# A change to a kernel

A Trainium2 kernel in Tile. Each change is traced through the code before it is run; then its result is given, and at the end why.

## The inputs

From the reference program:

~~~python
D_MODEL = 1024
BATCH = 1
SEQ = 256
DEPTH = 2
HEAD_DIM = 64
ATTN_Q_HEADS = 8
ATTN_KV_HEADS = 2
ATTN_GROUP = ATTN_Q_HEADS // ATTN_KV_HEADS
WINDOW = 128
ATTN_BLOCK = 128
ROPE_THETA = 10000.0
ATTN_WIDTH = ATTN_Q_HEADS * HEAD_DIM
KV_WIDTH = ATTN_KV_HEADS * HEAD_DIM
CONV_WIDTH = D_MODEL // 2
SHORT_CONV_K = 3
HY_SPLITS = (ATTN_WIDTH, KV_WIDTH, KV_WIDTH, CONV_WIDTH, CONV_WIDTH, CONV_WIDTH)
HY_IN_WIDTH = sum(HY_SPLITS)
HY_OUT_WIDTH = ATTN_WIDTH + CONV_WIDTH
GLA_HEADS = 4
GLA_KEY_DIM = D_MODEL // 2
GLA_VAL_DIM = D_MODEL
GLA_DK = GLA_KEY_DIM // GLA_HEADS
GLA_DV = GLA_VAL_DIM // GLA_HEADS
GLA_GATE_RANK = 16
GLA_GATE_NORMALIZER = 16.0
GLA_CHUNK = 64
GLA_SPLITS = (GLA_KEY_DIM, GLA_KEY_DIM, GLA_VAL_DIM, GLA_GATE_RANK, GLA_VAL_DIM)
GLA_IN_WIDTH = sum(GLA_SPLITS)
D_FF = 2816
FFN_CONV_K = 3
PLE_DIM = 256
MAX_POS_OFFSET = 1024
N_EVEN = (DEPTH + 1) // 2
N_ODD = DEPTH // 2
RMS_EPS = 1e-6
DEPTH_2 = 1
EPS = 1e-6
ROPE_THETA_2 = 500000.0
def setup_inputs(seed=0):
    out = dict(first_inputs(seed))
    for name, value in second_inputs(seed + 1).items():
        if name != "x":
            out[name + "_2"] = value
    return out
def setup_inputs(seed=0):
    import zlib
    import numpy as np
    out = dict(_drawn_inputs(seed))
    spreads = {}
    factors = {'ple_norm': 3.802,
     'hy_q_norm': 5.43,
     'hy_k_norm': 5.438,
     'hy_sinks': 4.496,
     'gla_gate_bias': 2.855,
     'norm_mix_g_2': 4.108,
     'da_lambda_2': 6.858,
     'da_subln_g_2': 8.0,
     'gate_bias_2': 8.0,
     'norm_mem_g_2': 8.0,
     'mem_kv_norm_g_2': 8.0,
     'norm_ffn_g_2': 28.064,
     'final_norm_g_2': 8.063}
    for name, (base, spread) in spreads.items():
        noise = np.random.default_rng([zlib.crc32(name.encode()), seed]).standard_normal(out[name].shape)
        drawn = base * np.exp(spread * noise) if base else spread * noise
        out[name] = __import__('jax').numpy.asarray(drawn.astype(out[name].dtype))
    for name, factor in factors.items():
        out[name] = (out[name] * factor).astype(out[name].dtype)
    return out
~~~

## The kernel

This version passes the check below. Parts that the changes do not touch are left out, as marked.

~~~python
import numpy as np
from contextlib import ExitStack
import concourse.bass as bass
from concourse import mybir
F32 = mybir.dt.float32
F32R = mybir.dt.float32r
BF16 = mybir.dt.bfloat16
I32 = mybir.dt.int32
U32 = mybir.dt.uint32
AF = mybir.ActivationFunctionType
OP = mybir.AluOpType
AX = mybir.AxisListType
PSUM = bass.MemoryType.PSUM
T = 256
AHEAD = 2
D = 1024
KD = 8
# ... lines 18 to 31 left out
    return np.take(w, order, axis=axis)
# ... lines 33 to 70 left out
def _pack_weights(inp):
# ... lines 72 to 83 left out
    def block(key):
# ... lines 85 to 152 left out
NSMALL = _n
# ... lines 154 to 181 left out
def _constants():
# ... lines 183 to 188 left out
    p1 = np.zeros((128, 128))
    p2 = np.zeros((128, 128))
# ... lines 191 to 204 left out
    c["wmask"] = np.concatenate([np.where(k > q, 0.0, NEG), np.where(k <= q, 0.0, NEG)], axis=1)
    gm = []
    for half in (32, 16, 8, 4, 2, 1):
        b = 2 * half
        gm.append((i[:, None] // b == i[None, :] // b) & (i[:, None] % b < half) & (i[None, :] % b >= half))
    gm.append(np.eye(128) > 0)
    c["gla"] = np.concatenate([g * 1.0 for g in gm], axis=1)
    a = np.concatenate([c[n] for n, _ in _CONST], axis=1).astype(np.float32)
    b = np.concatenate([c[n] for n, _ in _CONST2], axis=1).astype(np.float32)
    return np.ascontiguousarray(a), np.ascontiguousarray(b)
def _pack(inp):
# ... lines 216 to 222 left out
    return {
        "wts": _pack_weights(inp),
        "pu": np.ascontiguousarray(f["peer_u_2"][0]),
        "pv": np.ascontiguousarray(f["peer_v_2"][0]),
        "small": _pack_small(inp),
# ... lines 228 to 231 left out
        "p": np.concatenate([fm(f["p"][0, 0]), fm(f["p"][1, 0])], axis=1),
        "pos": np.concatenate([f["positions"], f["positions_2"]], axis=0),
        "glr": np.ascontiguousarray(glr.reshape(8, 128, 16).transpose(1, 0, 2).reshape(128, 128)),
        "gup": np.ascontiguousarray(f["gla_w_gate_up"][0]),
        "ggb": np.ascontiguousarray(f["gla_gate_bias"]),
        "ixw": np.ascontiguousarray(w2[:, 2880:2888].reshape(8, 128, 8).transpose(1, 0, 2).reshape(128, 64)),
        "lam": np.ascontiguousarray(f["da_lambda_2"].reshape(1, 256)),
        "keys": np.ascontiguousarray(keys.transpose(1, 3, 0, 2).reshape(128, 1024)),
    }
class _Kernel:
# ... lines 242 to 248 stand in the diff
        self.uid += 1
        return f"{s}_{self.uid}"
    def weight_pools(self, stack, raw_bufs, hl_bufs, side="left"):
        raw = stack.enter_context(self.tc.tile_pool(name=self.name("wraw"), bufs=raw_bufs, side=side))
        hl = stack.enter_context(self.tc.tile_pool(name=self.name("whl"), bufs=hl_bufs, side=side))
        self.wraw = self.wraw + [raw] * raw_bufs
# ... lines 255 to 261 stand in the diff
        nc = self.nc
        for i in range(len(self.parted), min(self.wi + n, len(self.plan))):
            if len(self.raw) == i:
                self.fetch()
            pool = self.whl[i % len(self.whl)]
# ... lines 267 to 273 stand in the diff
        i = self.wi
        assert self.plan[i] == key, (self.plan[i], key)
        self.ahead(1)
        self.wi += 1
        return self.parted[i]
    def start(self, gen):
        if next(gen, self) is not self:
            self.tasks.append(gen)
    def tick(self):
        for g in list(self.tasks):
            if next(g, self) is self:
                self.tasks.remove(g)
    def drain(self):
        while self.tasks:
            self.tick()
    def act(self, out, in_, func, **kw):
        nc, tc = self.nc, self.tc
        group = _SETS[func]
        nosync = mybir.DependencyInfo(mybir.DependencyClass.NoSync, mybir.DependencyReason.DATA)
        if group != self.act_set:
            ld = nc.scalar.add_instruction(
                mybir.InstLoadActFuncSet(name=nc.get_next_instruction_name(), act_func_set_id=group, ins=[], outs=[]))
            for name in self.act_users:
                tc.add_manual_dep(ld.ins, name, nosync, reason="tables in use")
            self.act_set, self.act_load, self.act_users = group, ld, []
        r = nc.scalar.activation(out, in_, func, **kw)
        tc.add_manual_dep(r.ins, self.act_load.ins.name, nosync, reason="tables loaded")
        self.act_users.append(r.ins.name)
        return r
    def mm3(self, ps, wh, wl, xh, xl, first, last):
        mm = self.nc.tensor.matmul
        mm(ps, lhsT=wh, rhs=xh, start=first, stop=False, skip_group_check=True)
        mm(ps, lhsT=wh, rhs=xl, start=False, stop=False, skip_group_check=True)
        mm(ps, lhsT=wl, rhs=xh, start=False, stop=last, skip_group_check=True)
    def mmps(self, shape=(128, 256), tag="mm"):
        return self.psum_mm.tile(list(shape), F32, tag=tag, name=self.name("mm"))
    def accps(self, shape=(128, 2, 256)):
        return self.psum_acc.tile(list(shape), F32, tag="acc", name=self.name("acc"))
    def nblock(self, xh, xl, *key):
        wh, wl = self.wblock(*key)
        ps = self.mmps()
# ... lines 315 to 323 left out
        ps = [self.mmps() for _ in range(n)]
# ... lines 325 to 349 left out
    def sm(self, key, j=0, w=1):
# ... lines 351 to 363 left out
        self.act(out, ps, AF.Ln, scale=1.0 / n, bias=self.eps[: out.shape[0]])
        self.act(out, out, AF.Exp, scale=-0.5)
    def bcast_rstd(self, pool, ssq, ones, n, tag="rstd", out=None):
        ps = self.psum_sm.tile([128, T], F32, tag="sm", name=self.name("st"))
        self.nc.tensor.matmul(ps, lhsT=ones, rhs=ssq, start=True, stop=True)
        r = pool.tile([128, T], F32, tag=tag, name=self.name("rs")) if out is None else out
# ... lines 370 to 372 left out
        ps = self.accps((128, 2))
        for tt in range(2):
            self.nc.tensor.matmul(ps[:, tt : tt + 1], lhsT=ssq[:, tt * 128 : tt * 128 + 128],
                                  rhs=self.ones[:, 0:1], start=True, stop=True)
        r = pool.tile([128, 2], F32, tag="rcol", name=self.name("rc"))
        self.rstd(r, ps[:, 0:2], D)
        return r
    def prep_tile(self, x, n, gain, ssq, xh, xl, eng=None):
# ... lines 381 to 386 left out
        return [pool.tile([128, KD, T], F32R, tag=t, name=self.name(t)) for t in ("xh", "xl")]
    def begin_norm(self, which=None):
        if which is not None:
            self.cur = which
        self.nrm = self.sets[self.cur]
        self.ssq = self.nrm.tile([128, T], F32, tag="ssq", name=self.name("ssq"))
        self.rs = self.nrm.tile([128, T], F32, tag="rstd", name=self.name("rs"))
        self.xh, self.xl = self.parts(self.nrm)
    def end_norm(self):
        self.due = self.nrm, self.ssq, self.rs
    def finish_norm(self):
        if self.due:
            pool, ssq, rs = self.due
# ... lines 400 to 412 left out
        nc.vector.tensor_scalar(ang, r, self.sm(freq), None, op0=OP.mult)
# ... lines 414 to 426 left out
        ps = self.accps((128, T))
        nc.tensor.matmul(ps, lhsT=perm, rhs=x, start=True, stop=True)
# ... lines 429 to 433 left out
    def softmax(self, pool, ps, nh, K, scale, sink=None, normalise=True):
# ... lines 435 to 437 left out
        nc.vector.tensor_reduce(mx, ps, axis=AX.X, op=OP.max)
# ... lines 439 to 447 left out
        for h in range(nh):
            self.act(e[:, h], ps[:, h], AF.Exp, bias=mx[:, h : h + 1], scale=scale,
                                 accum_out=sm_[:, h : h + 1])
# ... lines 451 to 460 left out
        ps = self.accps((128, 4, 128))
# ... lines 462 to 467 left out
    def pair_attention(self, p1, pool, q, k, v, masks, oh, ol, scale, sinks=None):
# ... lines 469 to 471 left out
        def scores(b):
            tt, g, js = banks[b]
            n, K, rows = len(js), 128 * (tt + 1), slice(64 * g, 64 * g + 64)
# ... lines 475 to 484 left out
        def turn(b):
            tt, g, js = banks[b]
            blocks = [e[b][:, i, kt * 128 : kt * 128 + 128] for i in range(len(js)) for kt in range(tt + 1)]
            pT[b] = self.transpose_bank(p1, blocks, f"pT{b}")
        def values(j):
            po = self.accps((128, T))
            for g in range(2):
                rows = slice(64 * g, 64 * g + 64)
                nc.tensor.matmul(po[rows, 0:128], lhsT=v[:, 0, rows], rhs=pT[g][:, j],
                                 start=True, stop=True, skip_group_check=True)
                p = pT[2 + 2 * (j // 2) + g]
                for kt in range(2):
                    nc.tensor.matmul(po[rows, 128:256], lhsT=v[:, kt, rows], rhs=p[:, 2 * (j % 2) + kt],
                                     start=kt == 0, stop=kt == 1, skip_group_check=True)
            self.split(oh[:, j], ol[:, j], po)
# ... lines 500 to 510 left out
    def run(self):
        nc, tc, ctx = self.nc, self.tc, self.ctx
        A = self.A
        cp = ctx.enter_context(tc.tile_pool(name="const", bufs=1))
# ... lines 515 to 524 left out
        self.last = cp.tile([128, 16], F32, name="lastg")
# ... lines 526 to 528 left out
        self.ident, self.ones, self.iota = c1[:, 0:128], c1[:, 128:256], c1[:, 256:384]
        with ExitStack() as s1:
            c2p = s1.enter_context(tc.tile_pool(name="const2", bufs=1))
            self.sets = [set_a, s1.enter_context(tc.tile_pool(name="nrmb", bufs=1))]
            self.small = c2p.tile([128, NSMALL], F32, name="small")
# ... lines 534 to 580 left out
    def done(self, s):
# ... lines 582 to 585 left out
    def hy_stage(self):
        nc, tc = self.nc, self.tc
        with tc.tile_pool(name="hy1", bufs=1) as p1, tc.tile_pool(name="hy2", bufs=2) as p2, \
                tc.tile_pool(name="hy4", bufs=4) as p4:
# ... lines 590 to 643 left out
            acc = self.acc4()
# ... lines 645 to 668 left out
    def ffn_stage(self, l, next_gain):
        nc, tc = self.nc, self.tc
        with tc.tile_pool(name="ff1", bufs=1) as p1, tc.tile_pool(name="ff2", bufs=4) as p2:
# ... lines 672 to 674 left out
            acc = None
# ... lines 676 to 714 left out
        with tc.tile_pool(name="pl2", bufs=3) as p2:
# ... lines 716 to 726 left out
    def gla_stage(self):
        nc, tc = self.nc, self.tc
        with tc.tile_pool(name="gl1", bufs=1) as p1:
# ... lines 730 to 734 left out
            with tc.tile_pool(name="gl0", bufs=1) as p0, tc.tile_pool(name="gl02", bufs=2) as p02:
# ... lines 736 to 747 left out
            with tc.tile_pool(name="gl3", bufs=1) as p3, tc.tile_pool(name="gl2", bufs=2) as p2:
# ... lines 749 to 780 left out
        xh, xl, rs = self.xh, self.xl, self.rs
# ... lines 782 to 790 left out
        ps = self.accps((128, T))
# ... lines 792 to 798 left out
        for tt in range(2):
# ... lines 800 to 821 left out
        mm(ps, lhsT=xh, rhs=wh, start=first, stop=False, skip_group_check=True)
        mm(ps, lhsT=xh, rhs=wl, start=False, stop=False, skip_group_check=True)
        mm(ps, lhsT=xl, rhs=wh, start=False, stop=last, skip_group_check=True)
# ... lines 825 to 831 left out
        self.act(e, e, AF.Exp, scale=-1.0)
    def gla_scores(self, p1, p2, g, q, k, v, so, oh, ol):
# ... lines 834 to 837 left out
        def prepare(level, half):
            gv = g.rearrange("p h (n a b) -> p (h n) a b", a=2, b=half)
            d = p2.tile([128, 4, T], F32, tag="gd", name=self.name("gd"))
            dv = d.rearrange("p h (n a b) -> p (h n) a b", a=2, b=half)
            ref = gv[:, :, 0, half - 1 : half].broadcast_to([128, gv.shape[1], half])
            nc.vector.tensor_tensor(dv[:, :, 0], ref, gv[:, :, 0], op=OP.subtract)
            nc.vector.tensor_tensor(dv[:, :, 1], gv[:, :, 1], ref, op=OP.subtract)
            self.act(d, d, AF.Exp)
            ops[level] = decayed(d, d)
# ... lines 847 to 881 left out
        for tt in range(2):
# ... lines 883 to 889 left out
        for c in range(3):
            rows = slice(64 * (c % 2), 64 * (c % 2) + 64)
# ... lines 892 to 940 left out
    def mix_stage(self):
        nc, tc = self.nc, self.tc
        with tc.tile_pool(name="mx1", bufs=1) as p1, tc.tile_pool(name="mx2", bufs=2) as p2:
            xh, xl, rs = self.xh, self.xl, self.rs
# ... lines 945 to 977 left out
            rcol = self.col_rstd(p1, self.ssq)
# ... lines 979 to 1009 left out
            pv = [self.mmps((128, 512)) for _ in range(2)]
# ... lines 1011 to 1024 left out
            gate = [p1.tile([128, 8, T], F32, name="gatea"), self.pp]
# ... lines 1026 to 1033 left out
            acc = None
            pend = []
            for m in range(4):
# ... lines 1037 to 1056 left out
                for _ in range(2 if m else 0):
                    n, mh, ml = pend.pop(0)
                    if acc is None:
                        acc = self.acc4()
# ... lines 1061 to 1064 left out
    def indexer(self, p1, p2, qi, ki, iw, amask):
# ... lines 1066 to 1071 left out
        def bank(tt, jj, g):
            K = 128 * (tt + 1)
            t, rows = slice(tt * 128, tt * 128 + 128), slice(64 * g, 64 * g + 64)
# ... lines 1075 to 1083 left out
        def best(tt, rounds):
# ... lines 1085 to 1088 left out
            if rounds[-1] == 7:
                nc.vector.tensor_scalar(amask[tt], sc[tt], -2.0e38, NEG, op0=OP.is_gt, op1=OP.mult)
                own = amask[tt][:, 128 * tt :]
# ... lines 1092 to 1098 left out
    def diff_attention(self, p1, pool, q, k, v, nlam, g08, oh, ol):
# ... lines 1100 to 1102 left out
        def scores(b):
            tt, heads, m = banks[b]
            n, K, rows = len(heads), 128 * (tt + 1), slice(64 * m, 64 * m + 64)
# ... lines 1106 to 1120 left out
        room = p1.tile([128, 8, 128], F32, tag="qi", name="aTroom")
        def turn(b):
            tt, heads, _ = banks[b]
            blocks = [e[b][0][:, i, kt * 128 : kt * 128 + 128] for i in range(len(heads)) for kt in range(tt + 1)]
            aT[b] = self.transpose_bank(p1, blocks, "aT4", None if b == 4 else room[:, 2 * b : 2 * b + 4])
        def values(h):
            ps = self.accps((128, T))
            c = slice(h * 128, h * 128 + 128)
            nc.tensor.matmul(ps[:, 0:128], lhsT=v[:, 0, c], rhs=aT[0][:, h], start=True, stop=True,
                             skip_group_check=True)
            p = aT[2 + 2 * (h // 2)]
            for kt in range(2):
                nc.tensor.matmul(ps[:, 128:256], lhsT=v[:, kt, c], rhs=p[:, 2 * (h % 2) + kt], start=kt == 0,
                                 stop=kt == 1, skip_group_check=True)
            o = pool.tile([128, T], F32, tag="ru", name=self.name("dao"))
            nc.scalar.copy(o, ps)
            sq = pool.tile([128, T], F32, tag="rw", name=self.name("dasq"))
            nc.scalar.activation(sq, ps, AF.Square)
            return h, o, sq
# ... lines 1140 to 1167 left out
    def mem_stage(self):
        nc, tc = self.nc, self.tc
        with tc.tile_pool(name="me1", bufs=1) as p1, tc.tile_pool(name="me2", bufs=2) as p2:
            xh, xl, rs = self.xh, self.xl, self.rs
# ... lines 1172 to 1185 left out
            def attend():
                for t in range(6):
                    if t < 4:
# ... lines 1189 to 1194 left out
                        e[hp, tt], _ = self.softmax(p2, ps, 2, 256, 128.0 ** -0.5)
# ... lines 1196 to 1200 left out
                    yield
            self.start(attend())
            pv = [self.mmps((128, 512)) for _ in range(2)]
            for i in range(4):
                wh, wl = self.wblock("memv", i)
                for kk in range(2):
                    c = slice(kk * 512, kk * 512 + 512)
                    k8 = 2 * i + kk
                    for tt in range(2):
                        t = slice(tt * 128, tt * 128 + 128)
                        self.mm3x(pv[tt], mh[:, k8, t], ml[:, k8, t], wh[:, c], wl[:, c], k8 == 0, k8 == 7)
                self.tick()
            for tt in range(2):
                nc.scalar.activation(v[:, tt], pv[tt], AF.Copy, scale=mcol[:, tt : tt + 1])
# ... lines 1215 to 1217 left out
            for h in range(4):
                po = self.mmps()
                for tt in range(2):
                    for kt in range(2):
                        nc.tensor.matmul(po[:, tt * 128 : tt * 128 + 128], lhsT=v[:, kt, h * 128 : h * 128 + 128],
                                         rhs=PT[h // 2, tt][:, 2 * (h % 2) + kt], start=kt == 0, stop=kt == 1,
                                         skip_group_check=True)
                self.split(oh[:, h], ol[:, h], po)
            acc = self.acc4()
            for kk in range(4):
                self.kblock(acc, oh[:, kk], ol[:, kk], kk == 0, kk == 3, "memo", kk)
            self.residual(acc, self.last[:, 0:8])
    def peer_stage(self):
# ... lines 1231 to 1238 stand in the diff
            rs = self.rs
            q = p1.tile([128, KD, T], F32, tag="q", name="peerq")
# ... lines 1241 to 1361 stand in the diff
        io = po.tile([128, 128], F32, tag="junk", bufs=1, name="io")
        v.tensor_tensor(io, self.ident, self.iota, op=OP.mult)
        cols = pw.tile([128, 4], F32, name="cols")
        ip, low, high = cols[:, 0:1], cols[:, 1:2], cols[:, 2:3]
        v.tensor_reduce(ip, io, axis=AX.X, op=OP.add)
        v.tensor_reduce(low, self.ident.rearrange("p (c h r) -> p c h r", c=4, h=2)[:, :, 0], axis=AX.XY, op=OP.add)
        v.tensor_scalar(high, low, -1.0, 1.0, op0=OP.mult, op1=OP.add)
        strips = [pw.tile([128, 4, 63], F32, name=f"strip{i}") for i in range(3)]
        for t in strips:
            nc.gpsimd.memset(t, 0.0)
        rs5 = self.rs.rearrange("p (t c h r) -> p t h c r", t=2, c=4, h=2)
        gate5 = slot[:, 1].rearrange("p (t c h r) -> p t h c r", t=2, c=4, h=2)
# ... lines 1374 to 1397 stand in the diff
                for c in range(4):
                    k = 32 * c + 16 * h + r
                    keep(nc.tensor.matmul(ps[:, c], lhsT=idb[:, k : k + 1].broadcast_to([128, 128]),
# ... lines 1401 to 1407 stand in the diff
            for h in range(2):
# ... lines 1409 to 1416 stand in the diff
                    junk = po.tile([128, 128], F32, tag="junk", bufs=1, name=self.name("junk"))
                    v.scalar_tensor_tensor(junk, self.iota, slot[:, 0, t : t + 1], bank[h][:, c], op0=OP.is_equal,
                                           op1=OP.mult, accum_out=a[:, h, c : c + 1])
            v.tensor_tensor(a, a, rs5[:, tt, :, :, r], op=OP.mult)
            self.act(a, a, AF.Gelu)
            w = w5[:, tt, :, :, r]
            v.tensor_tensor(w, a, gate5[:, tt, :, :, r], op=OP.mult)
# ... lines 1424 to 1516 stand in the diff
        hs = slice(h * 16, h * 16 + 16)
        pairs = [(c, tt) for c in range(2) for tt in range(2)]
        keys = p2.tile([128, 128], F32, tag="keys", bufs=1, name=self.name("keys"))
        nc.scalar.dma_start(keys, self.A["keys"][:, h * 128 : h * 128 + 128])
        ps = [self.accps((128, 2, 128)) for _ in range(2)]
        for c, tt in pairs:
            rows = slice(64 * c, 64 * c + 64)
            nc.tensor.matmul(ps[c][:, tt], lhsT=q[rows, tt * 128 : tt * 128 + 128], rhs=keys[rows], start=True, stop=True)
        if left:
            left()
        sc = self.x[:, 0:2].rearrange("p c (t k) -> p c t k", t=2)
        for c in range(2):
            nc.scalar.copy(sc[:, c], ps[c])
        st = p2.tile([128, 2, 2, 16], F32, tag="rst", bufs=1, name=self.name("rst"))
        it = p2.tile([128, 2, 2, 16], U32, tag="rit", bufs=1, name=self.name("rit"))
        itf = p2.tile([128, 2, 2, 16], F32, tag="ritf", bufs=1, name=self.name("ritf"))
        for c, tt in pairs:
            v.max(st[:, c, tt, 0:8], sc[:, c, tt])
        yield
        for c, tt in pairs:
            v.max_index(it[:, c, tt, 0:8], st[:, c, tt, 0:8], sc[:, c, tt])
        for c, tt in pairs[:2]:
            v.match_replace(sc[:, c, tt], st[:, c, tt, 0:8], sc[:, c, tt], -3.0e38)
        yield
        for c, tt in pairs[2:]:
            v.match_replace(sc[:, c, tt], st[:, c, tt, 0:8], sc[:, c, tt], -3.0e38)
        for c, tt in pairs:
            v.max(st[:, c, tt, 8:16], sc[:, c, tt])
        cand = self.x[:, 2:4]
        for tt in range(2):
            nc.gpsimd.tensor_tensor(cand[:, tt].rearrange("p (a b) -> p a b", a=16),
                                    st[:, 0, tt].unsqueeze(2).broadcast_to([128, 16, 16]),
                                    st[:, 1, tt].unsqueeze(1).broadcast_to([128, 16, 16]), op=OP.add)
        yield
        for c, tt in pairs:
# ... lines 1552 to 1556 left out
        for tt in range(2):
            v.max(best[tt][:, 0:8], cand[:, tt])
        for tt in range(2):
            v.max_index(pos[:, tt, 0:8], best[tt][:, 0:8], cand[:, tt])
        yield
        for tt in range(2):
            v.match_replace(cand[:, tt], best[tt][:, 0:8], cand[:, tt], -3.0e38)
        for tt in range(2):
            v.max(best[tt][:, 8:16], cand[:, tt])
        yield
        for tt in range(2):
            v.max_index(pos[:, tt, 8:16], best[tt][:, 8:16], cand[:, tt])
        pij = p2.tile([128, 2, 2, 16], U32, tag="pij", bufs=1, name=self.name("pij"))
# ... lines 1570 to 1573 left out
        yield
        io = self.iota[:, 0:16].unsqueeze(1).broadcast_to([128, 16, 16])
        eq = self.x[:, 0:4].rearrange("p n (a b) -> p n a b", a=16)
        for n, (c, tt) in enumerate(pairs):
            v.tensor_tensor(eq[:, n], pf[:, c, tt].unsqueeze(2).broadcast_to([128, 16, 16]), io, op=OP.is_equal)
            nc.gpsimd.tensor_tensor(eq[:, n], eq[:, n], itf[:, c, tt].unsqueeze(1).broadcast_to([128, 16, 16]),
                                    op=OP.mult)
        yield
        def last():
            for n, (c, tt) in enumerate(pairs):
                v.tensor_reduce(tok[:, tt, c, hs], eq[:, n], axis=AX.X, op=OP.add)
        return last
    def gates(self, p2, tok, slot, idxp, idxt, jrow):
        nc = self.nc
        twice = self.x[:, 0:2].rearrange("p a b -> p (a b)")[:, 0:384].rearrange("p (c s) -> p c s", c=2)
        for tt in range(2):
            gt = tok[:, tt, 2]
# ... lines 1591 to 1593 left out
            nc.vector.tensor_tensor(gv, gv, mx.unsqueeze(2).broadcast_to([128, 8, 16]), op=OP.subtract)
            self.act(gt, gt, AF.Exp)
            sm = p2.tile([128, 8], F32, tag="gsm", name=self.name("gsm"))
            nc.vector.tensor_reduce(sm, gv, axis=AX.X, op=OP.add)
            nc.vector.reciprocal(sm, sm)
            nc.vector.tensor_tensor(gv, gv, sm.unsqueeze(2).broadcast_to([128, 8, 16]), op=OP.mult)
            for c, w in ((0, 128), (128, 64)):
                nc.scalar.copy(jrow[:, tt, c : c + w], tok[:, tt, 1, 0:w])
# ... lines 1602 to 1608 stand in the diff
            for i in range(2):
                nc.tensor.transpose(pa[:, i], twice[:, i, 64:192], self.ident)
                nc.tensor.transpose(pb[:, i], twice[:, i, 0:128], self.ident)
            nc.tensor.transpose(pa[:, 2], tok[:, tt, 0], self.ident)
            t = slice(tt * 128, tt * 128 + 128)
            for h, ps in enumerate((pa, pb)):
                for i in range(2):
                    (nc.scalar.copy if i else nc.vector.tensor_copy)(
                        slot[:, i, t].rearrange("p (c h r) -> p h c r", c=4, h=2)[:, h],
                        ps[:, i].rearrange("p (c h r) -> p h c r", c=4, h=2)[:, h])
                p = slice(64 * h, 64 * h + 64)
                nc.vector.tensor_copy(
                    idxp[p, 64 * tt : 64 * tt + 64].rearrange("p (c r) -> p c r", c=4),
                    pa[p, 2].rearrange("p (c h r) -> p h c r", c=4, h=2)[:, h])
            yield
# ... lines 1624 to 1626 left out
def kernel(**inputs):
    import concourse.bacc as _bacc
    import concourse.tile as _tile
    from concourse.bass_utils import run_bass_kernel_spmd as _run
# ... lines 1631 to 1642 left out
~~~

## The check

Each version is built for the chip and then run in the instruction-level simulator with its race detector on. The run must end, and the outputs must be finite and agree with the reference within bounds. A version can fail by a data race, a semaphore race, a deadlock, NaN or inf, wrong values, a read of memory that it has not written, or a refusal by the build. The simulator fills memory that was never written with NaN and refuses most reads of bytes that still belong to an earlier tile. Tile gives a tile its slot at its first write; tiles of one tag take their slots in the order in which the code first writes them, while other ready work may be reordered; a deadlock over slots is found when the kernel is built. The race detector takes semaphore waits and drains, with what follows from them, as order. Queue order serves between TensorE's matmuls and transposes, except in the row-tile case below; on another engine it does not order a compute instruction's write after an earlier compute instruction's read, whatever the distance. It also counts as data races, when nothing orders them, two engines on one PSUM bank and 32-partition quadrant, reads included; two matmuls from different row tiles of one tiling mode into one bank and quadrant; and two Pool instructions in which different Q7 cores both read or both write the same 16 partitions, the cores being counted from each operand's start partition. A wait on an engine's compute instruction covers its earlier compute instructions. Most reads of SBUF or PSUM bytes last written under another tensor's name are refused, padding included.

## Change 1, to the kernel above

~~~diff
--- before.py
+++ after.py
@@ -242,7 +242,7 @@
     def __init__(self, ctx, tc, A, out, stop=None):
         self.ctx, self.tc, self.nc, self.A, self.out, self.stop = ctx, tc, tc.nc, A, out, stop
         self.uid = 0
-        self.tasks, self.due = [], None
+        self.tasks, self.due, self.until = [], None, None
         self.plan, self.wi, self.raw, self.parted, self.wraw, self.whl = _weight_plan(), 0, [], [], [], []
         self.act_set, self.act_load, self.act_users = None, None, []
     def name(self, s):
@@ -255,7 +255,11 @@
         self.whl = self.whl + [hl] * hl_bufs
     def fetch(self):
         i = len(self.raw)
-        raw = self.wraw[i % len(self.wraw)].tile([128, 1024], F32, tag="raw", name=self.name("raw"))
+        if i == self.until:
+            del self.wraw[3:]
+        raw = self.wraw[i % len(self.wraw)]
+        if not isinstance(raw, bass.AP):
+            raw = raw.tile([128, 1024], F32, tag="raw", name=self.name("raw"))
         self.nc.sync.dma_start(raw, self.A["wts"][i])
         self.raw.append(raw)
     def ahead(self, n):
@@ -267,7 +271,7 @@
             hi = pool.tile([128, 1024], F32R, tag="whi", name=self.name("whi"))
             lo = pool.tile([128, 1024], F32R, tag="wlo", name=self.name("wlo"))
             b = self.plan[i]
-            beside = b[0] == "u" and 8 <= b[1] < 78 and b[1] % 5 == 4
+            beside = b[0] == "u" and 8 <= b[1] < 120 and b[1] % 5 == 4
             self.split(hi, lo, self.raw[i], nc.gpsimd if beside else nc.vector)
             self.parted.append((hi, lo))
     def wblock(self, *key):
@@ -1231,8 +1235,8 @@
         nc, tc = self.nc, self.tc
         with ExitStack() as s:
             big = s.enter_context(tc.tile_pool(name="pbig", bufs=1))
-            room = big.tile([128, 4, 32 * T], F32, name="grid")
-            grid = room.rearrange("p q (t i) -> p t q i", i=32)
+            room = big.tile([128, 8, 16 * T], F32, name="grid")
+            grid = room.rearrange("p q (t r c i) -> p t c r q i", t=2, r=16, c=8)
             p2 = s.enter_context(tc.tile_pool(name="pe2", bufs=2))
             p1 = s.enter_context(tc.tile_pool(name="pe1", bufs=1))
             xh, xl = self.xh, self.xl
@@ -1241,121 +1245,126 @@
             def use(h, ps):
                 nc.vector.tensor_tensor(q[:, h], ps, rs, op=OP.mult)
             self.nblocks(xh, xl, [("peerq", h) for h in range(8)], use)
-            htok = room[:, 3, 0:2048].rearrange("p (t d) -> p t d", t=2)
-            xg = room[:, 2, 0:2048].rearrange("p (k t) -> p k t", k=KD)
+            own = [[room[:, k, 1024 * i : 1024 * i + 1024] for i in range(4)] for k in range(8)]
+            htok = own[7][3]
+            xg = room[:, 0, 0:1024].rearrange("p (k t) -> p k t", k=KD)
             for k in range(KD):
-                nc.scalar.activation(xg[:, k], self.x[:, k], AF.Copy, scale=self.last[:, k : k + 1])
-            for tt in range(2):
-                for b in range(2):
-                    ps = self.accps((128, 4, 128))
-                    for i in range(4):
-                        nc.tensor.transpose(ps[:, i], xg[:, 4 * b + i, tt * 128 : tt * 128 + 128], self.ident)
-                    (nc.scalar.copy if b else nc.vector.tensor_copy)(
-                        htok[:, tt, 512 * b : 512 * b + 512].rearrange("p (i k) -> p i k", i=4), ps)
+                nc.scalar.activation(xg[:, k], self.x[:, k, 0:128], AF.Copy, scale=self.last[:, k : k + 1])
+            for b in range(2):
+                ps = self.accps((128, 4, 128))
+                for i in range(4):
+                    nc.tensor.transpose(ps[:, i], xg[:, 4 * b + i], self.ident)
+                (nc.scalar.copy if b else nc.vector.tensor_copy)(
+                    htok[:, 512 * b : 512 * b + 512].rearrange("p (i k) -> p i k", i=4), ps)
             rcol = self.col_rstd(p1, self.ssq)
             xd = tc.dram_tile([128, KD * T], F32, name="xspill")
             nc.scalar.dma_start(xd, self.x.rearrange("p k t -> p (k t)"))
             tok = self.x[:, 5:8].rearrange("p a b -> p (a b)").rearrange("p (t c s) -> p t c s", t=2, c=3)
             slot = p1.tile([128, 2, T], F32, name="slotT")
             idxp = p1.tile([128, 128], U32, name="idxp")
-            idxt = p1.tile([128, 2, 48], U32, name="idxt")
+            idxt = p1.tile([128, 2, 64], U32, name="idxt")
             jrow = p1.tile([128, 2, 192], BF16, name="jrow")
             base = self.wi
-            self.routed = False
-            sums = []
+            self.heads, self.scored = 0, -1
+            self.wraw = self.wraw + own[4]
+            self.until = base + 58
             def routes():
                 left = None
                 for h in range(8):
-                    left = yield from self.routing(p2, h, q[:, h], tok, left)
-                    if h == 0:
-                        def left(last=left):
+                    def before(last=left, h=h):
+                        self.scored = h
+                        if last:
                             last()
-                            self.start(self.first_head(p1, base, room, htok, rcol, tok, sums))
+                            self.heads = h
+                    left = yield from self.routing(p2, h, q[:, h], tok, before)
                 left()
                 yield from self.gates(p2, tok, slot, idxp, idxt, jrow)
-                self.routed = True
-            self.start(routes())
+            self.start(self.paced(routes(), 0.68))
+            self.start(self.two_heads(p1, base, own, htok, rcol, tok, q))
             self.nblocks(xh, xl, [("u", i) for i in range(128)],
-                         lambda i, ps: nc.scalar.copy(grid[:, :, i // 32, i % 32], ps))
+                         lambda i, ps: nc.scalar.copy(grid[:, :, :, :, i // 16, i % 16],
+                                                      ps.rearrange("p (t c r) -> p t c r", t=2, c=8)))
             assert not self.tasks
             self.wstack.close()
-            nc.scalar.dma_start(self.x.rearrange("p k t -> p (k t)"), xd)
-            self.expert_sums(s, grid, room, slot, idxp, idxt, jrow, sums[0])
+            self.expert_sums(s, grid, own, slot, idxp, idxt, jrow, q.rearrange("p (t k) n -> p t (k n)", t=2), xd)
+    def paced(self, gen, rate):
+        n = t = 0
+        while True:
+            t += 1
+            while n < t * rate:
+                if next(gen, self) is self:
+                    return
+                n += 1
+            yield
     def row_load(self, out, table, idx):
         self.nc.gpsimd.indirect_dma_start(out, None, self.A[table], bass.IndirectOffsetOnAxis(ap=idx, axis=0))
-    def first_head(self, p1, base, room, htok, rcol, tok, sums):
+    def two_heads(self, p1, base, own, htok, rcol, tok, q):
         nc = self.nc
         v = nc.vector
-        idx = p1.tile([128, 2, 16], U32, name="idx0")
-        gate = p1.tile([128, 2, 16], F32, name="gate0")
-        a = p1.tile([128, 2, 16], F32, name="act0")
-        ring = [room[:, 3, 2048 + 1024 * i : 3072 + 1024 * i] for i in range(6)]
-        ring2 = [self.x[:, 4 * i : 4 * i + 4].rearrange("p a b -> p (a b)") for i in range(2)]
-        units = [(tt, k) for tt in range(2) for k in range(16)]
-        v.scalar_tensor_tensor(idx, tok[:, :, 0, 0:16], 128.0, tok[:, :, 1, 0:16], op0=OP.mult, op1=OP.add)
-        for n in range(6):
-            tt, k = units[n]
-            self.row_load(ring[n], "pu", idx[:, tt, k : k + 1])
-        v.tensor_tensor(gate, tok[:, :, 2, 0:16], tok[:, :, 2, 0:1].broadcast_to([128, 2, 16]), op=OP.subtract)
-        self.act(gate, gate, AF.Exp)
+        idx = p1.tile([128, 32], U32, name="idx0")
+        gate = p1.tile([128, 32], F32, name="gate0")
+        a = p1.tile([128, 32], F32, name="act0")
         sm = p1.tile([128, 2], F32, name="gsum0")
-        v.tensor_reduce(sm, gate, axis=AX.X, op=OP.add)
-        v.reciprocal(sm, sm)
-        v.tensor_tensor(gate, gate, sm.unsqueeze(2).broadcast_to([128, 2, 16]), op=OP.mult)
-        yield
-        yield
-        start = self.wi
-        for n, (tt, k) in enumerate(units):
-            while (self.wi - start) * 32 < n * (base + 72 - start):
+        acc = q[:, 0:4].rearrange("p k t -> p (k t)")
+        free = [(112, r) for r in own[7][0:3]] + [(96, r) for r in own[6]]
+        at = {}
+        loaded = 0
+        def block():
+            return self.wi - base
+        def load():
+            nonlocal loaded
+            while loaded < 64:
+                if loaded < 32 and self.heads <= loaded // 16:
+                    return
+                end = 20 + 1.45 * loaded
+                k = next((k for k, (b, _) in enumerate(free) if end < b), None)
+                if k is None:
+                    return
+                at[loaded] = free.pop(k)
+                n = loaded % 32
+                self.row_load(at[loaded][1], "pu" if loaded < 32 else "pv", idx[:, n : n + 1])
+                loaded += 1
+        for n in range(64):
+            while block() < 17 + 1.43 * n or n < 32 and self.heads <= n // 16 or n >= 32 and self.scored < 4:
+                if n % 16 == 0 and n < 32 and self.heads > n // 16 and not at:
+                    break
                 yield
-            row = ring[n % 6]
-            v.scalar_tensor_tensor(row, row, 1.0, htok[:, tt], op0=OP.mult, op1=OP.mult, accum_out=a[:, tt, k : k + 1])
-            if n + 6 < 32:
-                t2, k2 = units[n + 6]
-                self.row_load(row, "pu", idx[:, t2, k2 : k2 + 1])
-        v.tensor_tensor(a, a, rcol.unsqueeze(2).broadcast_to([128, 2, 16]), op=OP.mult)
-        self.act(a, a, AF.Gelu)
-        v.tensor_tensor(a, a, gate, op=OP.mult)
-        yield
-        while not self.routed:
-            yield
-        acc = p1.tile([128, 2, D], F32, tag="q", name="acctok")
-        sums.append(acc)
-        early = 14
-        rows = {}
-        def load(n):
-            tt, k = units[n]
-            rows[n] = ring[n % 6] if n < early else ring2[n % 2]
-            self.row_load(rows[n], "pv", idx[:, tt, k : k + 1])
-        for n in range(6):
-            load(n)
-        for n in range(early, early + 2):
-            load(n)
-        yield
-        yield
-        start = self.wi
-        for n, (tt, k) in enumerate(units):
-            if n < early:
-                while (self.wi - start) * early < n * (base + 94 - start):
+            if n in (0, 16):
+                h = n // 16
+                c = slice(16 * h, 16 * h + 16)
+                v.scalar_tensor_tensor(idx[:, c], tok[:, 0, 0, c], 128.0, tok[:, 0, 1, c], op0=OP.mult, op1=OP.add)
+                load()
+                g = gate[:, c]
+                v.tensor_scalar(g, tok[:, 0, 2, c], tok[:, 0, 2, 16 * h : 16 * h + 1], None, op0=OP.subtract)
+                self.act(g, g, AF.Exp, accum_out=sm[:, h : h + 1])
+                v.reciprocal(sm[:, h : h + 1], sm[:, h : h + 1])
+                v.tensor_scalar(g, g, sm[:, h : h + 1], None, op0=OP.mult)
+                for _ in range(3):
                     yield
-                assert self.wi - base < 95
+            if n not in at:
+                load()
+            end, row = at.pop(n)
+            assert block() < end, (n, block(), end)
+            if n < 32:
+                v.scalar_tensor_tensor(row, row, 1.0, htok, op0=OP.mult, op1=OP.mult, accum_out=a[:, n : n + 1])
             else:
-                while (self.wi - base - 95) * (32 - early) < (n - early) * 29:
-                    yield
-            w = a[:, tt, k : k + 1]
-            if k == 0:
-                v.tensor_scalar(acc[:, tt], rows[n], w, None, op0=OP.mult)
-            else:
-                v.scalar_tensor_tensor(acc[:, tt], rows[n], w, acc[:, tt], op0=OP.mult, op1=OP.add)
-            m = n + (6 if n < early else 2)
-            if m < (early if n < early else 32):
-                load(m)
-    def expert_sums(self, s, grid, room, slot, idxp, idxt, jrow, sums):
+                w = a[:, n - 32 : n - 31]
+                if n == 32:
+                    v.tensor_scalar(acc, row, w, None, op0=OP.mult)
+                else:
+                    v.scalar_tensor_tensor(acc, row, w, acc, op0=OP.mult, op1=OP.add)
+            free.append((end, row))
+            if n == 31:
+                free.append((112, htok))
+                v.tensor_scalar(a, a, rcol[:, 0:1], None, op0=OP.mult)
+                self.act(a, a, AF.Gelu)
+                v.tensor_tensor(a, a, gate, op=OP.mult)
+            load()
+    def expert_sums(self, s, grid, own, slot, idxp, idxt, jrow, sums, xd):
         nc, tc = self.nc, self.tc
         v = nc.vector
-        pv = s.enter_context(tc.tile_pool(name="pv", bufs=3, side="right"))
+        pv = s.enter_context(tc.tile_pool(name="pv", bufs=1, side="right"))
         po = s.enter_context(tc.tile_pool(name="poj", bufs=2, side="right"))
-        pools = [(pv, "v")] * 3 + [(self.nrm, "xh"), (self.nrm, "xl")]
         pw = s.enter_context(tc.tile_pool(name="pw", bufs=1, side="right"))
         idb = pw.tile([128, 128], BF16, name="idb")
         nc.scalar.copy(idb, self.ident)
@@ -1374,24 +1383,46 @@
         wT, small = (self.tmp.tile([128, T], F32, tag="sq", name=k) for k in ("wT", "wsmall"))
         w5 = wT.rearrange("p (t c h r) -> p t h c r", t=2, c=4, h=2)
         wtok = small[:, 0:128].rearrange("p (t k) -> p t k", t=2)
-        rows, onehot = {}, {}
-        taken = 0
+        diag = small[:, 128:256]
+        onehot = {}
         keep = tc.keep_in_program_order
-        def ring():
-            nonlocal taken
-            pool, tag = pools[taken % 5]
-            taken += 1
-            return pool.tile([128, 2, D], F32, tag=tag, name=self.name("vrow"))
-        def load(n):
-            rows[n] = []
-            for c in range(4):
-                if c % 2 == 0:
-                    t = ring()
-                k = 64 * (n // 16) + 16 * c + n % 16
-                self.row_load(t[:, c % 2], "pv", idxp[:, k : k + 1])
-                rows[n].append(t[:, c % 2])
+        xrows = [self.x[:, 4 * i : 4 * i + 4].rearrange("p a b -> p (a b)") for i in range(2)]
+        vrows = pv.tile([128, 6, D], F32, name="vrows")
+        free = xrows + [vrows[:, i] for i in range(6)]
+        for tag in ("xh", "xl"):
+            t = self.nrm.tile([128, 2, D], F32, tag=tag, name=self.name("vrow"))
+            free += [t[:, i] for i in range(2)]
+        units = {1: [(1, k) for k in range(64)], 0: [(0, k) for k in range(32, 64)]}
+        work = [("o", n) for n in range(16)]
+        for n in range(16):
+            work.append(("o", 16 + n))
+            work += [("u",) + u for u in units[1][4 * n : 4 * n + 4]]
+        work += [("u",) + u for u in units[0]]
+        at, nload, done = {}, 0, 0
+        def load():
+            nonlocal nload
+            while nload < len(work):
+                w = work[nload]
+                if w[0] == "o":
+                    if len(free) < 4:
+                        return
+                    at[w] = [free.pop(0) for _ in range(4)]
+                    tt, r = 1 - w[1] // 16, w[1] % 16
+                    for c, row in enumerate(at[w]):
+                        k = 64 * tt + 16 * c + r
+                        self.row_load(row, "pv", idxp[:, k : k + 1])
+                else:
+                    if not free:
+                        return
+                    at[w] = free.pop(0)
+                    self.row_load(at[w], "pv", idxt[:, w[1], w[2] : w[2] + 1])
+                nload += 1
+        def release(*rows):
+            for r in rows:
+                if done < 20 or not any(r is x for x in xrows):
+                    free.append(r)
         def second(n):
-            tt, r = divmod(n, 16)
+            tt, r = 1 - n // 16, n % 16
             oj = onehot[n] = po.tile([128, 2, 4, 128], F32, tag="oj", name=self.name("oj"))
             for h in range(2):
                 ps = self.mmps((128, 4, 128))
@@ -1401,7 +1432,7 @@
                                           rhs=jrow[:, tt, 64 - 64 * h : 192 - 64 * h], start=True, stop=True))
                 v.tensor_scalar(oj[:, h], ps, ip, None, op0=OP.is_equal)
         def weights(n):
-            tt, r = divmod(n, 16)
+            tt, r = 1 - n // 16, n % 16
             oj = onehot.pop(n)
             a = pw.tile([128, 2, 4], F32, tag="a8", bufs=2, name=self.name("a8"))
             bank = []
@@ -1409,8 +1440,8 @@
                 ps = self.mmps((128, 4, 128))
                 bank.append(ps)
                 for c in range(4):
-                    t = 128 * tt + 32 * c + 16 * h + r
-                    keep(nc.tensor.matmul(ps[:, c], lhsT=oj[:, h, c], rhs=grid[:, t], start=True, stop=True))
+                    keep(nc.tensor.matmul(ps[:, c].rearrange("p (q i) -> p q i", q=8), lhsT=oj[:, h, c],
+                                          rhs=grid[:, tt, 2 * c + h, r], start=True, stop=True))
             for h in range(2):
                 for c in range(4):
                     t = 128 * tt + 32 * c + 16 * h + r
@@ -1424,93 +1455,96 @@
             for h in range(2):
                 p = slice(64 * h, 64 * h + 64)
                 nc.scalar.copy(strips[n % 3][p, :, 31 + 16 * h], w[p, h])
-        def add(n, acc):
+            if r % 8 == 7:
+                b = 2 * tt + r // 8
+                free.extend(own[k][b] for k in range(8))
+        def add(n):
             r = n % 16
-            t = rows.pop(n)
+            rows = at.pop(("o", n))
             for hf in range(2):
                 for c in range(4):
-                    keep(nc.tensor.matmul(acc[hf][32 * c : 32 * c + 32], lhsT=strips[n % 3][:, c, 31 - r : 63 - r],
-                                          rhs=t[c][:, hf * 512 : hf * 512 + 512], start=r == 0, stop=r == 15,
+                    keep(nc.tensor.matmul(acc[n // 16][hf][32 * c : 32 * c + 32],
+                                          lhsT=strips[n % 3][:, c, 31 - r : 63 - r],
+                                          rhs=rows[c][:, hf * 512 : hf * 512 + 512], start=r == 0, stop=r == 15,
                                           skip_group_check=True))
+            release(*rows)
         def turn(tt):
-            ps = self.accps((128, 128))
+            ps = self.mmps((128, 128))
             nc.tensor.transpose(ps, wT[:, 128 * tt : 128 * tt + 128], self.ident)
             v.tensor_scalar(wtok[:, tt], ps[:, 64:128], low, None, op0=OP.mult)
             v.scalar_tensor_tensor(wtok[:, tt], ps[:, 0:64], high, wtok[:, tt], op0=OP.mult, op1=OP.add)
-        own = [room[:, k, 1024 * i : 1024 * i + 1024] for i in range(4) for k in range(4)]
-        units = [(tt, k) for tt in range(2) for k in range(48)]
-        loaded = done = 0
-        def load_units(n):
-            nonlocal loaded
-            for n in range(n):
-                if loaded < len(units):
-                    tt, k = units[loaded]
-                    self.row_load(own[loaded % 16], "pv", idxt[:, tt, k : k + 1])
-                    loaded += 1
-        def add_units(n):
-            nonlocal done
-            for n in range(n):
-                tt, k = units[done]
-                v.scalar_tensor_tensor(sums[:, tt], own[done % 16], wtok[:, tt, 16 + k : 17 + k], sums[:, tt],
-                                       op0=OP.mult, op1=OP.add)
-                done += 1
-        load(0)
-        load(1)
+        def unit(tt, k, product):
+            row, w = at.pop(("u", tt, k)), wtok[:, tt, k : k + 1]
+            if product:
+                nc.scalar.activation(diag, self.ident, AF.Copy, scale=w)
+                for hf in range(2):
+                    keep(nc.tensor.matmul(acc[1 - tt][hf], lhsT=diag, rhs=row[:, hf * 512 : hf * 512 + 512],
+                                          start=False, stop=False, skip_group_check=True))
+            elif (tt, k) == (1, 0):
+                v.tensor_scalar(sums[:, tt], row, w, None, op0=OP.mult)
+            else:
+                v.scalar_tensor_tensor(sums[:, tt], row, w, sums[:, tt], op0=OP.mult, op1=OP.add)
+            release(row)
+        load()
         second(0)
         second(1)
         weights(0)
+        acc = {}
         for n in range(32):
+            done = n
+            if n == 20:
+                free[:] = [r for r in free if not any(r is x for x in xrows)]
             if n + 2 < 32:
-                load(n + 2)
                 second(n + 2)
             if n + 1 < 32:
                 weights(n + 1)
+            load()
             if n % 16 == 0:
-                acc = [self.accps((128, 512)) for _ in range(2)]
-            add(n, acc)
+                acc[n // 16] = [self.accps((128, 512)) for _ in range(2)]
+            add(n)
+            load()
             if n % 16 == 14:
-                turn(n // 16)
-            if n % 16 == 15:
-                for hf in range(2):
-                    c = slice(hf * 512, hf * 512 + 512)
-                    v.tensor_tensor(sums[:, n // 16, c], sums[:, n // 16, c], acc[hf], op=OP.add)
-            if n == 15:
-                load_units(6)
+                turn(1 - n // 16)
             if n >= 16:
-                load_units(3)
-                add_units(3)
-        load_units(10)
-        half = lambda: ring().rearrange("p a (k t) -> p (a k) t", t=128)[:, 0:4]
-        self.finish(half, 0, sums[:, 0])
-        for n in range(48):
-            add_units(1)
-            load_units(1)
-        self.finish(half, 1, sums[:, 1])
-    def finish(self, half, tt, sums):
-        nc = self.nc
+                for k in range(4 * (n - 16), 4 * (n - 16) + 4):
+                    unit(1, k, k % 4 == 3)
+                    load()
+        assert not any(r is x for w in at.values() for r in (w if isinstance(w, list) else [w]) for x in xrows)
+        nc.scalar.dma_start(self.x.rearrange("p k t -> p (k t)"), xd)
+        load()
+        for k in range(32, 64):
+            unit(0, k, k % 3 == 1)
+            load()
+            if k == 40:
+                self.close(1, sums, acc[0])
+        self.close(0, sums, acc[1])
+    def close(self, tt, sums, acc):
+        nc = self.nc
+        for hf in range(2):
+            c = slice(hf * 512, hf * 512 + 512)
+            nc.vector.tensor_tensor(sums[:, tt, c], sums[:, tt, c], acc[hf], op=OP.add)
         t = slice(tt * 128, tt * 128 + 128)
         gain = self.last[:, 8:16]
         for b in range(2):
-            ps = self.accps((128, 4, 128))
+            ps = self.mmps((128, 4, 128))
             for i in range(4):
                 c = 128 * (4 * b + i)
-                nc.tensor.transpose(ps[:, i], sums[:, c : c + 128], self.ident)
+                nc.tensor.transpose(ps[:, i], sums[:, tt, c : c + 128], self.ident)
             nc.vector.tensor_tensor(self.x[:, 4 * b : 4 * b + 4, t], self.x[:, 4 * b : 4 * b + 4, t], ps, op=OP.add)
+        y = sums[:, tt].rearrange("p (k t) -> p k t", k=KD)
         ps = self.psum_sm.tile([128, 128], F32, tag="sm", name=self.name("st"))
         for b in range(2):
-            y = half()
-            nc.scalar.activation(y, self.x[:, 4 * b : 4 * b + 4, t], AF.Square)
+            nc.scalar.activation(y[:, 4 * b : 4 * b + 4], self.x[:, 4 * b : 4 * b + 4, t], AF.Square)
             for i in range(4):
-                nc.tensor.matmul(ps, lhsT=self.ones, rhs=y[:, i], start=b == i == 0, stop=b == 1 and i == 3)
+                nc.tensor.matmul(ps, lhsT=self.ones, rhs=y[:, 4 * b + i], start=b == i == 0, stop=b == 1 and i == 3)
         rs = self.nrm.tile([128, T], F32, tag="ssq", name=self.name("rs"))[:, 0:128]
         self.rstd(rs, ps, D)
         outv = self.out.rearrange("p (k t) -> p k t", k=KD)
         for b in range(2):
-            y = half()
             for i in range(4):
                 n = 4 * b + i
-                nc.vector.scalar_tensor_tensor(y[:, i], self.x[:, n, t], gain[:, n : n + 1], rs, op0=OP.mult, op1=OP.mult)
-            nc.sync.dma_start(outv[:, 4 * b : 4 * b + 4, t], y)
+                nc.vector.scalar_tensor_tensor(y[:, n], self.x[:, n, t], gain[:, n : n + 1], rs, op0=OP.mult, op1=OP.mult)
+            nc.sync.dma_start(outv[:, 4 * b : 4 * b + 4, t], y[:, 4 * b : 4 * b + 4])
     def routing(self, p2, h, q, tok, left):
         nc = self.nc
         v = nc.vector
@@ -1602,7 +1636,7 @@
                 nc.scalar.copy(twice[:, 0, c : c + w], tok[:, tt, 0, 0:w])
                 nc.scalar.copy(twice[:, 1, c : c + w], gt[:, 0:w])
             nc.vector.scalar_tensor_tensor(tok[:, tt, 1], tok[:, tt, 0], 128.0, tok[:, tt, 1], op0=OP.mult, op1=OP.add)
-            nc.vector.tensor_copy(idxt[:, tt], tok[:, tt, 1, 16:64])
+            nc.vector.tensor_copy(idxt[:, tt], tok[:, tt, 1, 0:64])
             nc.gpsimd.tensor_copy(tok[:, tt, 0, 0:64], tok[:, tt, 1, 64:128])
             nc.gpsimd.tensor_copy(tok[:, tt, 0, 64:128], tok[:, tt, 1, 64:128])
             pa, pb = self.accps((128, 4, 128)), self.accps((128, 4, 128))
~~~

### Trace

1. The diff, hunk by hunk.
- `__init__`: adds `self.until`.
- `fetch`: `wraw` entries may be slices instead of pools, and `del self.wraw[3:]` runs at index `until`.
- `ahead`: more u blocks are split on Pool.
- `peer_stage`: `room` becomes [128, 8, 4096] with a new `grid` view, `own[k][i]` row slices and one-token-half `htok`. `idxt` is 64 wide, `routes` is paced, and `two_heads` replaces `first_head` with tiles `idx0`, `gate0`, `act0` and `gsum0`.
- `expert_sums`: a new row pool `vrows`, a `free` list, product units on TensorE, and reversed token halves.
- `finish` becomes `close`.
- `gates`: copies 64 columns into `idxt`.

2. `grid` geometry. The old `room` holds 4 * 32 * 256 = 32768 floats and the new one 8 * 16 * 256 = 32768, so its size is unchanged. A row of 4096 is (t 2, r 16, c 8, i 16), with strides 2048, 128, 16 and 1. Block i writes `grid[:, :, :, :, i // 16, i % 16]`, a [128, 2, 8, 16] view, from `ps.rearrange("p (t c r) -> p t c r", t=2, c=8)`; the shapes match. Block 0 writes q 0, block 64 q 4 and block 127 q 7, i 15. In `weights`, index `2 * c + h` is token // 16 within its half, and q with i gives 128 columns. This closes.

3. `own[k][b]` covers floats 1024b to 1024b+1023 of row k, which is t = b // 2 and r in one half of 8. `weights` frees it after `r % 8 == 7` with `b = 2 * tt + r // 8`. The reader matmuls precede the later loads in program order. This closes.

4. Could raw weights in `own[4]` be overwritten by `grid`? Row 4 is first written at block 64. Fetches from index base+58 on use only `self.wraw[:3]`. `fetch` sits directly before the split in `ahead`, so every split of an earlier raw is emitted before block 64's copy. Whether `nblocks` fetches further ahead is in left-out lines; the printed lines close it.

5. `xg` is `room[:, 0, 0:1024]`. The transposes read it before block 0's grid copy is emitted. `htok` is `own[7][3]`, whose two 512-column writes cover all 1024. It goes to `free` only after n = 31. This closes.

6. `two_heads`: who writes `idx`, and when? `idx` is [128, 32]. Its only writer is inside `if n in (0, 16):`, namely `v.scalar_tensor_tensor(idx[:, c], ...)` with c = 0:16 at n = 0 and c = 16:32 at n = 16. The reader is `self.row_load(at[loaded][1], "pu" if loaded < 32 else "pv", idx[:, n : n + 1])` inside `load()`, with `n = loaded % 32`. The only guard on the reader that concerns the readiness of its indices is `if loaded < 32 and self.heads <= loaded // 16: return`, which asks whether the routing of that head has ended, not whether `idx` has been formed.

7. First trips. `free` starts with 3 + 4 = 7 rows. At n = 0, `idx[:, 0:16]` is written and `load()` takes seven rows, so indices 0 to 6 are loaded. Each later n consumes one row, does `free.append((end, row))` and calls `load()`. After unit n, `loaded` is n + 8 while the guards allow it. After n = 8, indices 0 to 15 are loaded. After n = 9, `load()` tries index 16. The end test is 20 + 1.45 * 16 = 43.2 < 96, so a row is found. The outcome depends on `self.heads` being at least 2.

8. When does `heads` reach 2? `before` for h = 2 sets it, called by `routing` through `if left: left()` ahead of its first yield. With Y yields per head, that is step 2Y + 1 of `routes`. The printed part of `routing` has seven yields: after the first `max`, after the first two `match_replace`, after `cand`, after `pos`, after `best`, after the `pij` block, and after `eq`. One more could be hidden in the omitted lines. `paced` gives 0.68 steps per tick. With a tick per block, Y = 7 reaches step 15 near tick 21, Y = 8 reaches step 17 near tick 24, and Y = 9 reaches step 19 near tick 27. Unit 9 waits for block 17 + 1.43 * 9 = 29.9, so `heads` is already 2 there.

9. Does that rest on the left-out tick rate? Let R be ticks per block. `assert not self.tasks` after 128 blocks needs about 0.68 * 128 * R >= 8Y + 2, so R is at least (8Y + 2) / 87. Unit 15 runs from block 17 + 21.45 = 38.45. By then the steps are at least 0.68 * 38 * (8Y + 2) / 87, about 2.4Y + 0.6, which exceeds 2Y for every Y. So any tick rate that lets the build finish makes `heads` 2 before n = 16, and some `load()` among n = 9 to 15 emits index 16 early. If the rate were lower, the assertion would stop the build instead.

10. Can anything restore the order? The escape `if n % 16 == 0 and n < 32 and self.heads > n // 16 and not at: break` acts only when n itself is 0 or 16, so it cannot advance the write. Tile takes dependencies from program order: the gather reading `idx[:, 16:17]` is emitted before the instruction that writes `idx[:, 16:32]`. The later write therefore waits on the read, not the other way round. `idx` is a fresh `p1` tile whose columns 16 to 31 have no other writer. The indirect gather takes its row offsets from bytes this kernel has not written under `idx0`.

11. Other places. `acc = q[:, 0:4]` is first written at n = 32, which waits for `self.scored < 4` to clear; `scored` becomes 4 after head 4's score matmuls, so the reads of heads 0 to 3 precede it. The last unit, n = 63, has load end 111.35 < 112 and runs near block 107. `self.x` rows leave `free` at n = 20, and an assertion covers the reload from `xd`. In `expert_sums` the products use `start=False` between the r = 0 and r = 15 matmuls of the same group for tt = 1 at first, with `acc[0]` already complete; the set bits make them accumulate, as the Trainium skill's PSUM page describes for a matmul without `first_mm`. No earlier failure appears there.

12. Ranking. The early gather is met first, around block 30 of the u phase, and is fixed by emission order, so it holds on every schedule. The forecast is a read of index columns that were never written, refused by the simulator or met as an out-of-bounds row.

Verdict before the run: it reads memory that it has not written, or goes out of bounds (chance of passing: 6 in 100).

### Result

The version read memory that it had not written, or went out of bounds.

~~~text
RuntimeError: Attempt to read data for sbuf tensor idx0_12221 (id: 1617) accessed memory that's uninitialized
~~~

## Trying a fix

Steps 6 to 10 found this fault. Tensor `idx0_12221` is the tile `idx0`, whose columns 16 to 31 are written only at n = 16, after a `load()` has gathered through column 16. The guard must count halves formed, not heads routed.

~~~diff
--- before.py
+++ after.py
@@ -1309,5 +1309,5 @@
         free = [(112, r) for r in own[7][0:3]] + [(96, r) for r in own[6]]
         at = {}
-        loaded = 0
+        loaded = formed = 0
         def block():
             return self.wi - base
@@ -1315,5 +1315,5 @@
             nonlocal loaded
             while loaded < 64:
-                if loaded < 32 and self.heads <= loaded // 16:
+                if loaded < 32 and formed <= loaded // 16:
                     return
                 end = 20 + 1.45 * loaded
@@ -1334,4 +1334,5 @@
                 c = slice(16 * h, 16 * h + 16)
                 v.scalar_tensor_tensor(idx[:, c], tok[:, 0, 0, c], 128.0, tok[:, 0, 1, c], op0=OP.mult, op1=OP.add)
+                formed = h + 1
                 load()
                 g = gate[:, c]
~~~

Index 16 now waits for the second write of `idx`. At n = 16 `at` is empty, so the existing `break` serves, and all seven rows are free in their former order, with limits of 96 and 112 blocks. The three yields end far below those limits. No space is added. The remaining risk is a fault in `expert_sums` or the weight fetches that the early stop hid. Chance of passing: 77 in 100.

The patched version passed the check.

The run confirms that idx is now written before each gather that reads it, and that no later fault was hidden; the patched version was not run on a chip. The patch cures the fault. It gives up the early loads of indices 16 to 22 during units 9 to 15: they now start at n = 16, with three yields to cover them. Forming the second head's indices as soon as its routing ends would keep that overlap.

## Why change 1 failed

A read emitted before the only write of its bytes finds them unwritten; this follows from the message and the code. The end of a head's routing makes `tok` ready, not `idx`. Before the change `first_head` wrote both token halves of `idx` in one instruction ahead of its first gather. A chip would be harmed (not run): seven gathers would take leftover bytes as row offsets and feed units 16 to 22.

The trace in hindsight. The forecast was right for the real cause. Steps 6 and 7 decided it, and step 10 confirmed that no other writer exists.

One step is false. Step 11 puts the products "between the r = 0 and r = 15 matmuls of the same group". Units of tt = 1 start at n = 16 and those of tt = 0 after the loop, so both come after their group's r = 15; the step's own "already complete" fits that.

Steps 8 and 9 rested on the left-out tick in `nblocks` and hidden yields; the result settles that `self.heads` reached 2 early enough. Step 4 left a fetch order open, but it does not matter: `wblock` has split every earlier block before block 64's copy can be emitted, and the patched version keeps these lines.

To carry over. When a change fills an index tile in parts and lets a look-ahead loader gather through it, check that the write of that part is emitted before every gather that reads it. A guard that tests only the readiness of the source does not ensure this. Count how far the loader runs ahead of the write.
